# A change to a kernel

A Trainium2 kernel in raw Bass. Each change is traced through the code before it is run; then its result is given, and at the end why.

## The inputs

From the reference program:

~~~python
D_MODEL = 1024
BATCH = 1
SEQ = 256
DEPTH = 2
N_MIXERS = 2
N_HEADS = 4
QK_DIM = D_MODEL // (2 * N_HEADS)
V_DIM = D_MODEL // N_HEADS
CHUNK = 128
GATE_CAP = 15.0
CONV_WIDTH = 3
D_FF = 4 * D_MODEL
EPS = 1e-6
N_MLSTM_LAYERS = (DEPTH + 1) // 2
N_CONV_LAYERS = DEPTH // 2
QK_COLS = N_HEADS * QK_DIM
MLSTM_IN = 2 * QK_COLS + 2 * D_MODEL + 2 * N_HEADS
CONV_IN = 3 * D_MODEL
DEPTH_2 = 1
N_MEM = 256
D_MIX = D_MODEL
RET_WIDTH = D_MIX // 2
RET_HEADS = 4
RET_HEAD_DIM = RET_WIDTH // RET_HEADS
POOL_WIDTH = D_MIX - RET_WIDTH
POOL_WINDOWS = (2, 4, 8, 16)
POOL_GROUP = POOL_WIDTH // len(POOL_WINDOWS)
IN_COLS = 4 * RET_WIDTH + POOL_WIDTH
ROPE_BASE = 10000.0
XA_HEADS = 4
XA_HEAD_DIM = D_MODEL // XA_HEADS
D_FF_2 = ((8 * D_MODEL // 3 + 255) // 256) * 256
_drawn_inputs = setup_inputs
def setup_inputs(seed=0):
    out = dict(first_inputs(seed))
    for name, value in second_inputs(seed + 1).items():
        if name != "x":
            out[name + "_2"] = value
    return out
def setup_inputs(seed=0):
    import zlib
    import numpy as np
    out = dict(_drawn_inputs(seed))
    spreads = {}
    factors = {'mix_norm_g_2': 8.0,
     'ret_gn_g_2': 8.0,
     'pool_scale_2': 3.168,
     'xa_norm_g_2': 8.0,
     'mem_norm_g_2': 8.0,
     'ffn_norm_g_2': 8.0,
     'ffn_conv_b_2': 39.329}
    for name, (base, spread) in spreads.items():
        noise = np.random.default_rng([zlib.crc32(name.encode()), seed]).standard_normal(out[name].shape)
        drawn = base * np.exp(spread * noise) if base else spread * noise
        out[name] = __import__('jax').numpy.asarray(drawn.astype(out[name].dtype))
    for name, factor in factors.items():
        out[name] = (out[name] * factor).astype(out[name].dtype)
    return out
~~~

## The kernel

This version passes the check below. Parts that the changes do not touch are left out, as marked.

~~~python
import math
from contextlib import ExitStack
import numpy as np
import concourse.bass as bass
from concourse import mybir
P = 128
T = 256
TT = T // P
D = 1024
C = D // P
F1 = 4 * D
F2 = ((8 * D // 3 + 255) // 256) * 256
# ... lines 13 to 17 left out
XH = D // NH
# ... lines 19 to 26 left out
HL = 2
PHASES = [
    ("qk", 4, 4, "V"), ("v", 4, 4, "A"), ("o", 4, 4, "V"),
    ("out0", 4, 4, "A"), ("f4", 1, 1, "A"), ("f0", 1, 1, "V"), ("up0", 16, 16, "V"), ("down0", 16, 4, "A"), ("f1", 1, 1, "V"),
    ("cin", 12, 12, "AVV"), ("out1", 4, 4, "A"), ("f5", 1, 1, "A"), ("f2", 1, 1, "V"),
    ("up1", 16, 16, "V"), ("down1", 16, 4, "A"), ("f6", 1, 1, "A"), ("f3", 1, 1, "V"),
    ("rq", 4, 4, "V"), ("ru", 2, 2, "V"), ("rv", 2, 2, "A"), ("rg", 2, 2, "V"), ("out2", 4, 4, "V"),
    ("wq", 4, 4, "V"), ("f7", 1, 1, "A"), ("wo", 4, 4, "V"),
    ("fup", 2 * F2 // 256, 2 * F2 // 256, "V"), ("fdown", F2 // P // 2, 4, "V"),
]
SLAB0, GROUP0, DRAIN = {}, {}, []
_s = _g = 0
_count = {"A": 0, "V": 0}
for _name, _ns, _ng, _eng in PHASES:
    SLAB0[_name], GROUP0[_name] = _s, _g
    for _i in range(_ng):
        _e = _eng[_i % len(_eng)]
        _count[_e] += 1
        DRAIN.append((_e, _count[_e]))
    _s, _g = _s + _ns, _g + _ng
SLABS = _s
PCOL, _c = {}, 0
for _name, _n in [("g00", C), ("g01", C), ("g02", C), ("g03", C), ("g10", C), ("g11", C), ("g12", C), ("g13", C),
                  ("ghn", C), ("wconv", 3 * C), ("gmix", C), ("gret", NH), ("pscale", NH), ("gxa", C), ("gmem", C),
                  ("gffn", C), ("fw", 3 * 2 * F2 // P), ("fb", 2 * F2 // P), ("gfin", C), ("bgates", 2 * NH)]:
# ... lines 52 to 55 left out
FC = F2 // P
NORMS = ["pre", "pre", "post", "pre", "post", "pre", "post", "pre", "post", "pre", "pre", "pre", "last"]
def build(nc, xT, memT, pos, weights, wgate, params, poolw, tri, mask, select, decay, freq, recount, out):
# ... lines 59 to 61 left out
    with ctx:
# ... lines 63 to 72 left out
        def sem(name):
            return ctx.enter_context(nc.semaphore(name))
        raw = [sb(f"raw{i}", [P, SLAB], f32) for i in range(RAW)]
        wH = [sb(f"wH{i}", [P, SLAB], f32r) for i in range(HL)]
        wL = [sb(f"wL{i}", [P, SLAB], f32r) for i in range(HL)]
# ... lines 78 to 82 left out
        rtok = sb("rtok", [P, TT], f32)
# ... lines 84 to 90 left out
        ident = sb("ident", [P, P], f32)
        ones = sb("ones", [P, P], f32)
        Rs = sb("Rs", [P, T], f32)
# ... lines 94 to 99 left out
        sq = [squares[:, i, :, :] for i in range(4)]
# ... lines 101 to 118 left out
        hH = sb("hH", [P, F1 // P, T], f32r, at)
        hL = sb("hL", [P, F1 // P, T], f32r, at)
# ... lines 121 to 210 left out
        pn = ctx.enter_context(nc.psum_tensor("pn", [P, 512], f32))
        pa = ctx.enter_context(nc.psum_tensor("pa", [P, 512], f32))
        pb = ctx.enter_context(nc.psum_tensor("pb", [P, 512], f32))
        pc = ctx.enter_context(nc.psum_tensor("pc", [P, 512], f32))
        bank_of = (pb, pc, pn, pa)
        s_raw = [sem(f"raw_loaded{i}") for i in range(RAW)]
        s_hi, s_lo = sem("weights_hi"), sem("weights_lo")
        s_slab = sem("slab_done")
        s_half = sem("first_half_done")
        s_first = sem("first_half_loaded")
        s_group = sem("glu_group_done")
        s_drain = {"A": sem("drained_act"), "V": sem("drained_dve")}
        s_par, s_cst, s_mem = sem("params_loaded"), sem("ident_and_wgates_loaded"), sem("memory_loaded")
        s_x = [sem(f"x_loaded{i}") for i in range(4)]
        s_set, s_causal = sem("constants_set"), sem("masks_loaded")
        s_xnH, s_xn = sem("xn_hi"), sem("xn_ready")
        s_mmH, s_mm = sem("memory_hi"), sem("memory_ready")
        s_sq, s_sqa = sem("squares"), sem("squares_added")
        s_sum, s_ms, s_r, s_R = sem("sumsq"), sem("mean_sq"), sem("r_ready"), sem("R_done")
        s_Rs = sem("R_kept")
        s_t, s_xadd, s_xaddV = sem("y_scaled"), sem("x_added_pool"), sem("x_added_dve")
        s_dch, s_ach, s_pch = sem("dve_chain"), sem("act_chain"), sem("pool_chain")
        s_mixH, s_mix = sem("mix_hi"), sem("mix_ready")
        s_hs, s_hidH, s_hid = sem("hidden_squared"), sem("hidden_hi"), sem("hidden_ready")
        s_wgs, s_gates, s_gz, s_gt, s_gcap, s_sp = [sem("gates_" + n) for n in (
            "weights_gained", "multiplied", "biased", "tanh", "capped", "softplus")]
        s_cum, s_av, s_avT, s_mrow, s_mT, s_md, s_em = [sem("m_" + n) for n in (
            "log_sums", "a", "a_turned", "row_maxima", "maxima_turned", "minus_m", "exp_minus_m")]
        s_osig = sem("output_gate_sigmoid")
        s_S, s_darg, s_dexp, s_P, s_num, s_numk = [sem("head_" + n) for n in (
            "scores", "exponents", "decays", "probabilities", "numerator", "numerator_kept")]
        s_hms, s_hr, s_hn, s_hT, s_mixf = [sem("head_" + n) for n in ("mean_sq", "r", "normed", "turned", "gated")]
        s_u, s_cv, s_cf = [sem("conv_" + n) for n in ("input", "last_tap", "output")]
        s_pos, s_rc = sem("positions_loaded"), sem("retention_consts_loaded")
        s_trig, s_trigd = sem("angles_ready"), sem("sine_cosine")
        s_rot, s_ropc, s_rops, s_rqk = [sem("rotary_" + n) for n in ("halves_swapped", "cosine_part", "sine_part", "done")]
        s_rS, s_rs, s_rO, s_ro = [sem("ret_" + n) for n in ("scores", "decayed", "output", "output_kept")]
        s_rsum, s_rms, s_rr, s_rR, s_rscaled, s_rsg, s_ry = [sem("ret_" + n) for n in (
            "sumsq", "mean_sq", "r", "R", "scaled", "gate_silu", "gated")]
        s_pool, s_pw, s_pf = [sem("pool_" + n) for n in ("means", "multiplied", "scaled")]
        s_xs, s_xneg, s_xe, s_xpn, s_xT, s_xpT, s_xo = [sem("xa_" + n) for n in (
# ... lines 252 to 257 stand in the diff
            return par[:, PCOL[name] + i:PCOL[name] + i + n]
        def over_pair(ap):
            return ap.rearrange("p (a t) -> p a t", a=1).to_broadcast([P, 2, T])
        def slot(g):
            return po[g % 2]
        def kept_before(norm):
            pre = sum(k == "pre" for k in NORMS[:norm])
            return pre, norm - pre
        def squares_added(norm):
            pre, other = kept_before(norm)
            return 5 * pre + 3 * other
        def group_done(p):
            ends = [(2 * FC * (q + 1) - 1) % 16 for q in range(p + 1)]
            s = SLAB0["fdown"] + (2 * FC * (p + 1) - 1) // 16
            if ends[p] == 15:
                return s_slab, s + 1
            if ends[p] == 7:
                return s_half, s + 1
            return s_group, sum(e % 8 != 7 for e in ends)
        block = ctx.enter_context(nc.Block())
        @block.sync
        def _(sp):
            sp.dma_start(x[:, 0:2, :], xT[:, 0:2, :]).then_inc(s_x[0], 16)
            sp.dma_start(par[:, :], params).then_inc(s_par, 16)
# ... lines 282 to 287 left out
            for dst, src in [(ident[:, :], tri[1, :, :]), (wg[:, :, :], wgate)]:
# ... lines 289 to 303 left out
            sp.wait_ge(s_slab, SLAB0["f6"])
            for dst, src in [(decayt[:, :, :], decay), (poolwt[:, :, :], poolw), (recountt[:, :, :], recount)]:
                sp.dma_start(dst, src).then_inc(s_rc, 16)
            with sp.Fori(stop, SLABS // RAW) as i:
                for j in range(RAW):
                    load(i * RAW + j, j)
            for s in range(SLABS // RAW * RAW, SLABS):
                load(s, s % RAW)
            for p in range(4):
                if p < 3:
                    sp.wait_ge(s_outv, p + 1)
# ... lines 315 to 319 left out
        def _(pe):
            def weights_ready(s, half):
                pe.wait_ge(s_lo, s * 2 + half + 1)
            def slot_free(g):
                if g >= 2:
                    e, n = DRAIN[g - 2]
                    pe.wait_ge(s_drain[e], n)
            def products(psum, n, w, k, aH, aL, ac, start, stop):
                wc = slice(k * 256 + n * P, k * 256 + (n + 1) * P)
                pe.matmul(psum[:, n, 0:T], wH[w][:, wc], aH[:, ac, :], start=start, stop=False)
                pe.matmul(psum[:, n, 0:T], wH[w][:, wc], aL[:, ac, :], start=False, stop=False)
                return pe.matmul(psum[:, n, 0:T], wL[w][:, wc], aH[:, ac, :], start=False, stop=stop)
            def slab(s, w, psum, aH, aL, c0=0, first=True, last=True, ready=None, between={}):
                for k in range(8):
                    if k % 4 == 0:
                        weights_ready(s, k // 4)
                    if ready and k % 2 == 0:
                        pe.wait_ge(ready[0], ready[1] + k // 2 + 1)
                    for n in range(2):
                        mm = products(psum, n, w, k, aH, aL, c0 + k, first and k == 0, last and k == 7)
                    if k == 3:
                        mm.then_inc(s_half, 1)
                    if k in between:
                        between[k]()
                mm.then_inc(s_slab, 1)
            def slab_by_token(s, w, psum, aH, aL, between={}):
                for k in range(8):
                    if k % 4 == 0:
                        weights_ready(s, k // 4)
                    wc = slice(k * 256, k * 256 + 256)
                    for t in range(TT):
# ... lines 351 to 353 left out
                        mm = pe.matmul(psum[:, t, 0:256], aH[:, k, tc], wL[w][:, wc], start=False, stop=k == 7)
                    if k == 3:
                        mm.then_inc(s_half, 1)
                    if k in between:
                        between[k]()
                mm.then_inc(s_slab, 1)
            def phase_slab(name, i, aH, aL, by_token=False, ready=None, between={}):
                s, g = SLAB0[name] + i, GROUP0[name] + i
                slot_free(g)
                if by_token:
                    slab_by_token(s, s % HL, slot(g), aH, aL, between)
                else:
                    slab(s, s % HL, slot(g), aH, aL, ready=ready, between=between)
# ... lines 367 to 370 left out
            def norm_sums(n):
                if n:
                    pre, other = kept_before(n)
                    if NORMS[n - 1] == "pre":
                        pe.wait_ge(s_Rs, pre)
# ... lines 376 to 380 left out
                pe.wait_ge(s_sq, 4 * n + 4)
                for t in range(TT):
                    tc = slice(t * P, t * P + P)
                    squared = [sq[0][:, 0, tc]]
                    if NORMS[n] != "pre":
                        squared += [sq[3][:, 0, tc], sq[3][:, 1, tc]]
                    for k, chunk in enumerate(squared):
                        mm = pe.matmul(pn[:, t:t + 1], chunk, ones[:, 0:1], start=k == 0, stop=k == len(squared) - 1)
                mm.then_inc(s_sum, 1)
            def norm_spread(n):
# ... lines 391 to 393 left out
                r = rmem if n == 1 else rtok
                for t in range(TT):
                    mm = pe.matmul(pn[:, 128 + t * P:128 + (t + 1) * P], r[:, t:t + 1].to_broadcast([P, P]), ident[:, :],
                                   start=True, stop=True)
                mm.then_inc(s_R, 1)
            def norm(n):
                return {2: lambda: norm_sums(n), 5: lambda: norm_spread(n)}
            def scores(h):
                bank, row = (pc, pn) if h % 2 else (pa, pb)
# ... lines 403 to 410 left out
            def numerator(h):
                pe.wait_ge(s_P, NH)
                pe.wait_ge(s_drain["A"], h + 1)
# ... lines 414 to 421 left out
            def turn_head(h):
                pe.wait_ge(s_hn, h + 1)
                if h == 0:
                    pe.wait_ge(s_Rs, 2)
                else:
                    pe.wait_ge(s_mixf, h)
                for e in range(2):
                    for t in range(TT):
                        mm = pe.transpose(pn[:, e * T + t * P:e * T + t * P + P],
                                          hn[h % 2][:, t, e * P:(e + 1) * P], ident[:, :])
                mm.then_inc(s_hT, 1)
            def gates(t, chunks):
                pe.wait_ge(s_wgs, 1)
                for k in chunks:
                    mm = pe.matmul(pa[:, t * 8:t * 8 + 8], x[:, k, t * P:(t + 1) * P], wgs[:, k, :], start=k == 0, stop=k == C - 1)
                if t == TT - 1 and k == C - 1:
                    mm.then_inc(s_gates, 1)
            def log_sums():
# ... lines 440 to 442 left out
                pe.matmul(pa[:, 0:NH], trit[:, :], softp[:, 0, :], start=True, stop=True)
                pe.matmul(pa[:, NH:2 * NH], trit[:, :], softp[:, 1, :], start=True, stop=False)
                pe.matmul(pa[:, NH:2 * NH], ones[:, :], softp[:, 0, :], start=False, stop=True).then_inc(s_cum, 1)
            def turn_a():
                pe.wait_ge(s_av, 1)
                for t in range(TT):
                    mm = pe.transpose(pb[0:NH, t * P:(t + 1) * P], av[:, t, :], ident[:, :])
                mm.then_inc(s_avT, 1)
            def turn_maxima():
                pe.wait_ge(s_mrow, 1)
                pe.wait_ge(s_Rs, 1)
                for t in range(TT):
                    mm = pe.transpose(pn[:, t * NH:(t + 1) * NH], mrow[0][:, P + t * P:P + (t + 1) * P], ident[0:NH, 0:NH])
                mm.then_inc(s_mT, 1)
            def first_scores():
                pe.wait_ge(s_drain["V"], 4)
# ... lines 459 to 461 left out
            for _ in range(14):
                pe.matmul(pn[:, 0:P], ones[:, :], ones[:, :], start=True, stop=True)
# ... lines 464 to 485 left out
            def mlp(layer, feed, n_norm, names):
                up, down = f"up{layer}", f"down{layer}"
                s0, g0 = SLAB0[up], GROUP0[up]
                d0 = DRAIN[g0][1]
# ... lines 490 to 492 left out
                with pe.Fori(0, 3) as i:
                    for j in range(4):
                        pe.wait_ge(s_drain["V"], i * 4 + (d0 + 4 + j - 2))
                        slab(i * 4 + (s0 + 4 + j), (s0 + j) % HL, slot(g0 + j), xnH, xnL)
                s0, g0 = SLAB0[down], GROUP0[down]
                d0 = DRAIN[g0][1]
                with pe.Fori(0, 2) as i:
                    for j in range(2):
                        slot_free(g0 + j)
                        pe.wait_ge(s_drain["A"], i * 2 + (d0 + j - 2))
                        for kk in range(4):
                            b = s0 + 4 * j + kk
                            slab(i * 8 + b, b % HL, slot(g0 + j), hH, hL, c0=8 * kk, first=kk == 0, last=kk == 3,
# ... lines 506 to 513 left out
            def ret_scores(h):
# ... lines 515 to 517 left out
                bank = pc if h % 2 else pa
                pe.matmul(bank[:, 0:T], rk[:, h, 0:P], rq[:, h, :], start=True, stop=True)
                pe.matmul(bank[:, T:T + P], rk[:, h, P:T], rq[:, h, P:T], start=True, stop=True).then_inc(s_rS, 1)
            def ret_values(h):
                pe.wait_ge(s_rs, h + 1)
                pe.wait_ge(s_drain["A"], DRAIN[GROUP0["rv"] + 1][1])
                if h == 1:
                    pe.wait_ge(s_rs, NH)
                if h == 2:
                    pe.wait_ge(s_Rs, kept_before(10)[0])
# ... lines 528 to 533 left out
            def pool_product(j):
# ... lines 535 to 540 left out
                for e in range(2):
                    mm = pe.matmul((pb if j else pa)[:, e * T:(e + 1) * T], poolwt[:, 2 * j + e, :], pooled[:, e, :], start=True, stop=True)
                mm.then_inc(s_pw, 1)
            def head_squares():
                pe.wait_ge(s_ro, NH)
                for h in range(NH):
                    for t in range(TT):
                        mm = pe.matmul(pn[:, h * TT + t:h * TT + t + 1], rosq[:, h, t * P:(t + 1) * P], ones[:, 0:1],
                                       start=True, stop=True)
                mm.then_inc(s_rsum, 1)
            def head_spread(h):
                pe.wait_ge(s_rr, 1)
                bank, c = pc if h >= 2 else pa, h % 2 * T
                for t in range(TT):
                    mm = pe.matmul(bank[:, c + t * P:c + (t + 1) * P], rr8[:, h, t:t + 1].to_broadcast([P, P]), ident[:, :],
                                   start=True, stop=True)
                mm.then_inc(s_rR, 1)
# ... lines 558 to 569 left out
            def xa_scores(h):
                pe.wait_ge(s_drain["V"], DRAIN[GROUP0["wq"] + h][1])
                bank = pn if h % 2 else pa
                if h == 0:
                    pe.wait_ge(s_drain["V"], DRAIN[GROUP0["f3"]][1])
                elif h == 1:
                    pe.wait_ge(s_Rs, kept_before(10)[0] + 1)
                else:
                    pe.wait_ge(s_xe, h - 1)
                for t in range(TT):
                    for c in range(2):
                        mm = pe.matmul(bank[:, t * T:(t + 1) * T], xq[h % 2][:, c, t * P:(t + 1) * P], memk[:, 2 * h + c, :],
                                       start=c == 0, stop=c == 1)
                mm.then_inc(s_xs, 1)
            def xa_turn(h):
# ... lines 585 to 587 left out
                for m in range(TT):
                    for t in range(TT):
                        mm = pe.transpose(pb[:, m * T + t * P:m * T + (t + 1) * P], xpn[h % 2][:, t, m * P:(m + 1) * P],
                                          ident[:, :])
                mm.then_inc(s_xT, 1)
            def xa_values(h):
                pe.wait_ge(s_xpT, h + 1)
                pe.wait_ge(s_drain["A"], DRAIN[GROUP0["f7" if h == 3 else "f6"]][1])
                if h:
                    pe.wait_ge(s_mix, 12 + h)
                for c in range(2):
                    for m in range(TT):
                        mm = pe.matmul(pc[:, c * T:(c + 1) * T], memv[:, m, h * XH + c * P:h * XH + (c + 1) * P],
                                       xpT[h % 2][:, m, :], start=m == 0, stop=m == 1)
                mm.then_inc(s_xo, 1)
            phase_slab("wq", 0, xnH, xnL, ready=(s_xn, 20))
            phase_slab("wq", 1, xnH, xnL, between=norm(10))
            phase_slab("wq", 2, xnH, xnL, between={0: lambda: xa_scores(0), 2: lambda: xa_scores(1)})
            phase_slab("wq", 3, xnH, xnL, between={1: lambda: xa_turn(0), 3: lambda: xa_scores(2), 4: lambda: xa_values(0),
                                                   6: lambda: xa_turn(1)})
            fill(7, {1: lambda: xa_scores(3), 2: lambda: xa_values(1), 4: lambda: xa_turn(2), 6: lambda: xa_values(2)})
            for i in range(4):
                phase_slab("wo", i, mixH, mixL, ready=(s_mix, 12) if i == 0 else None,
                           between={0: lambda: xa_turn(3), 2: lambda: xa_values(3)} if i == 0 else {})
            s0, g0 = SLAB0["fup"], GROUP0["fup"]
            d0 = DRAIN[g0][1]
            phase_slab("fup", 0, xnH, xnL, ready=(s_xn, 24))
            phase_slab("fup", 1, xnH, xnL, between=norm(11))
            with pe.Fori(0, (FT // 2 - 2) // 4) as i:
                for j in range(4):
                    pe.wait_ge(s_drain["V"], i * 4 + (d0 + j))
                    slab(i * 4 + (s0 + 2 + j), (s0 + j) % HL, slot(g0 + j), xnH, xnL)
# ... lines 620 to 626 stand in the diff
                        if at_ % 8 == 0:
                            weights_ready(s, at_ // 8)
                        if g == 0 and k % 2 == 0 and n == 0:
                            pe.wait_ge(s_f, k // 2 + 1)
                        mm = products(slot(g0 + g), n, s % HL, at_ // 2, hH, hL, k, k == 0, k == FC - 1)
                        if at_ == 7:
                            mm.then_inc(s_half, 1)
                        elif at_ == 15:
# ... lines 635 to 640 stand in the diff
        def _(act):
            def split(b, i=None, turns=0, halves=(0, 1)):
                if i is None and b >= SLABS:
                    return
                loaded = 16 * (b // RAW + 1)
                for half in halves:
                    if b == 0 and half == 0:
                        act.wait_ge(s_first, 16)
                    else:
                        act.wait_ge(s_raw[b % RAW], loaded if i is None else i * (16 * turns // RAW) + loaded)
                    if b >= HL:
                        act.wait_ge((s_half, s_slab)[half], b - 1 if i is None else i * turns + (b - 1))
                    hs = slice(half * HALF, (half + 1) * HALF)
                    act.activation(wH[b % HL][:, hs], raw[b % RAW][:, hs], ACT.Copy).then_inc(s_hi, 1)
            chain = [0]
            def link(instruction):
                chain[0] += 1
                instruction.then_inc(s_ach, 1)
                act.wait_ge(s_ach, chain[0])
            def feed_hi(p, gain, ready):
                act.wait_ge(*ready)
                for c in (2 * p, 2 * p + 1):
                    act.activation(xnH[:, c, :], x[:, c, :], ACT.Identity, scale=col(gain, c)).then_inc(s_xnH, 1)
            def feed_squares(p):
                act.activation(sq[p], x[:, 2 * p:2 * p + 2, :], ACT.Square).then_inc(s_sq, 1)
# ... lines 666 to 668 left out
            def mem_pair(p):
                act.wait_ge(s_mem, 16)
                act.wait_ge(s_sum, 1)
                for c in (2 * p, 2 * p + 1):
                    act.activation(memH[:, c, :], mem[:, c, :], ACT.Identity, scale=col("gmem", c)).then_inc(s_mmH, 1)
                act.activation(sq[p], mem[:, 2 * p:2 * p + 2, :], ACT.Square).then_inc(s_sq, 1)
            def keep_R(n, dst):
                act.wait_ge(s_R, n + 1)
                act.activation(dst, pn[:, 128:128 + T], ACT.Copy).then_inc(s_Rs, 1)
            def group(name, i):
                act.wait_ge(s_slab, SLAB0[name] + i + 1)
                return slot(GROUP0[name] + i)
            def keep_values(name, i, dst, r, norm_done):
                psum = group(name, i)
                act.wait_ge(s_r, norm_done)
                for t in range(TT):
                    k = act.activation(dst(t), psum[:, t, 0:256], ACT.Identity, scale=r[:, t:t + 1])
                k.then_inc(s_drain["A"], 1)
            def keep_y(psum, g, gain):
                act.activation(squares[:, g, :, :], psum[:, :, 0:T], ACT.Square).then_inc(s_sq, 1)
                for e in range(2):
                    if isinstance(g, int):
                        dst, by = y[:, 2 * g + e, :], col(gain, 2 * g + e)
                    else:
                        dst, by = y[:, bass.ts(g * 2 + e, 1), :], par[:, bass.ts(g * 2 + (PCOL[gain] + e), 1)]
                    k = act.activation(dst, psum[:, e, 0:T], ACT.Identity, scale=by)
                k.then_inc(s_drain["A"], 1)
            def mix_hi(src, pair, done):
                act.wait_ge(*done)
                act.activation(mixH[:, 2 * pair:2 * pair + 2, :], src, ACT.Copy).then_inc(s_mixH, 1)
            act.wait_ge(s_set, 1)
            act.activation(warm[:, :], ones[:, 0:1], ACT.Square)
# ... lines 701 to 709 left out
            keep_R(0, Rs[:, :])
# ... lines 711 to 713 left out
            act.activation(gt[:, :, :], gz[:, :, :], ACT.Tanh, scale=1.0 / CAP).then_inc(s_gt, 1)
            act.wait_ge(s_gcap, 1)
            link(act.activation(fexp[:, :, :], gcap[:, :, NH:2 * NH], ACT.Exp, scale=-1.0))
# ... lines 717 to 721 left out
            def keep_vx(h):
                keep_values("v", h, lambda t: vx[:, t, h, 0:VD], rtok, 1)
# ... lines 724 to 727 left out
            def gate_o(i):
                act.wait_ge(s_drain["V"], DRAIN[GROUP0["o"] + i][1])
                act.activation(sigo[:, 2 * i:2 * i + 2, :], sigo[:, 2 * i:2 * i + 2, :], ACT.Sigmoid).then_inc(s_osig, 1)
            def keep_numerator(h):
# ... lines 732 to 736 left out
                for t, bank in enumerate((pc, pb)):
                    act.activation(num[h % 2][:, t, :], bank[:, 0:VD + 1], ACT.Copy)
                    k = act.activation(junk[:, :], bank[:, 0:VD], ACT.Square, accum_out=ssq[:, h, t:t + 1])
# ... lines 740 to 760 left out
            keep_R(1, Rm[:, :])
# ... lines 762 to 800 left out
            def mlp(layer, gain, n_norm):
                up, down = f"up{layer}", f"down{layer}"
                s0 = SLAB0[up]
                d0 = DRAIN[GROUP0[up]][1]
                def square(n, i=None):
                    def at(v, m=4):
                        return v if i is None else i * m + v
                    act.wait_ge(s_drain["V"], at(d0 + n))
                    act.activation(hsq[n % 2][:, :, :], hrelu[n % 2][:, :, :], ACT.Square).then_inc(s_hs, 1)
                    act.wait_ge(s_hs, at(16 * layer + n + 1))
                    dst = hH[:, 2 * n:2 * n + 2, :] if i is None else hH[:, bass.ts(i * 4 + n, 2), :]
                    act.activation(dst, hsq[n % 2][:, :, :], ACT.Copy).then_inc(s_hidH, 1)
                for n in range(4):
                    split(s0 + n + 2)
                    if n == 0:
                        keep_R(n_norm, Rs[:, :])
# ... lines 817 to 827 left out
                with act.Fori(0, 2) as i:
                    for j in range(2):
                        for kk in range(4):
                            b = s0 + 4 * j + kk
                            split(b + 2, i, 8, halves=(0,))
                            if kk == 3:
                                act.wait_ge(s_slab, i * 8 + (b + 1))
                                keep_y(slot(GROUP0[down] + j), i * 2 + j, gain)
# ... lines 836 to 841 left out
            for i in range(12):
                split(c0 + i + 2)
                if i == 0:
                    keep_R(5, Rs[:, :])
                j = i // 3
                if i % 3 == 0:
                    psum = group("cin", i)
                    if j:
                        act.wait_ge(s_drain["V"], DRAIN[GROUP0["cin"] + i - 2][1])
                    act.activation(csb[:, :, :], psum[:, :, 0:T], ACT.Copy).then_inc(s_drain["A"], 1)
                elif i % 3 == 1:
                    act.wait_ge(s_u, j + 1)
                    for e in range(2):
                        k = act.activation(conv[:, e, :], upad[:, e, 2:], ACT.Identity, scale=col("wconv", 2 * C + 2 * j + e))
# ... lines 856 to 863 left out
            for i in range(4):
                split(r0 + i + 2)
                if i == 0:
                    keep_R(9, Rs[:, :])
                act.wait_ge(s_drain["V"], DRAIN[GROUP0["rq"] + i][1])
# ... lines 869 to 871 left out
                act.activation(rot[0:64, :, :], src[64:128, :, :], ACT.Copy, scale=-1.0)
                act.activation(rot[64:128, :, :], src[0:64, :, :], ACT.Copy).then_inc(s_rot, 1)
            def keep_o(h):
                act.wait_ge(s_rO, h + 1)
                act.activation(ro[:, h, :], bank_of[h][:, 0:T], ACT.Copy)
                act.activation(rosq[:, h, :], bank_of[h][:, 0:T], ACT.Square).then_inc(s_ro, 1)
            def silu_g(i):
                act.wait_ge(s_drain["V"], DRAIN[GROUP0["rg"] + i][1])
                act.activation(rsg[:, 2 * i:2 * i + 2, :], rsg[:, 2 * i:2 * i + 2, :], ACT.Silu).then_inc(s_rsg, 1)
            def pool_out(j):
# ... lines 882 to 884 left out
                for e in range(2):
                    k = act.activation(yret[:, e, :], (pb if j else pa)[:, e * T:(e + 1) * T], ACT.Identity, scale=col("pscale", 2 * j + e))
# ... lines 887 to 891 left out
            for i in range(2):
                split(u0 + i + 4)
                keep_values("rv", i, lambda t: rv[:, t, i * 256:(i + 1) * 256], rtok, 10)
# ... lines 895 to 904 left out
            def residual(name):
                return lambda p: (s_drain["V"], DRAIN[GROUP0[name] + p][1])
# ... lines 907 to 909 left out
            def softmax(h):
# ... lines 911 to 913 left out
                bank = pn if h % 2 else pa
                for t in range(TT):
                    k = act.activation(xp[h % 2][:, t, :], bank[:, t * T:(t + 1) * T], ACT.Exp, scale=XH ** -0.5,
# ... lines 917 to 920 left out
            def keep_turned(h):
# ... lines 922 to 924 left out
                act.activation(xpT[h % 2][:, :, :], pb[:, :].rearrange("p (m t) -> p m t", m=TT), ACT.Copy).then_inc(s_xpT, 1)
            q0 = SLAB0["wq"]
            split(q0 + 2)
            keep_R(10, Rs[:, :])
# ... lines 929 to 949 left out
            s0, d0 = SLAB0["fup"], DRAIN[GROUP0["fup"]][1]
            side = [cgate, cval]
            wcol, bcol = PCOL["fw"] + 2 * FT, PCOL["fb"]
            def taps(n, i=None):
                def at(v, m=4):
                    return v if i is None else i * m + v
                act.wait_ge(s_drain["V"], at(d0 + n))
# ... lines 957 to 961 left out
                for e in range(2):
# ... lines 963 to 967 left out
                    k = act.activation(side[n % 2][:, e, :], apad[n % 2][:, e, 2:], ACT.Identity, scale=w, bias=b)
                k.then_inc(s_fc, 1)
            def behind(n, i=None):
# ... lines 971 to 975 left out
                else:
                    m = n // 2
                    act.wait_ge(s_fh, at(m + 1, 2))
                    dst = hH[:, 2 * m:2 * m + 2, :] if i is None else hH[:, bass.ts(i * 2 + m, 2), :]
                    act.activation(dst, cval[:, :, :], ACT.Copy).then_inc(s_fH, 1)
            split(s0 + 2)
            keep_R(11, Rs[:, :])
            taps(0)
            split(s0 + 3)
            behind(0)
            taps(1)
            with act.Fori(0, (FT // 2 - 2) // 4) as i:
                for j in range(4):
                    split(s0 + 4 + j, i, 4)
                    behind(1 + j, i)
                    taps(2 + j, i)
            def last_squares(p):
                feed_squares(p)
                for c in (2 * p, 2 * p + 1):
                    k = act.activation(y[:, c, :], x[:, c, :], ACT.Identity, scale=col("gfin", c))
                k.then_inc(s_gained, 1)
            s0 = SLAB0["fdown"]
            behind(FT // 2 - 1)
            for s in range(s0 + 2, SLABS):
                split(s)
                for p in range(4):
# ... lines 1002 to 1009 stand in the diff
            chain = [0]
            def link(instruction):
                chain[0] += 1
                instruction.then_inc(s_dch, 1)
                dve.wait_ge(s_dch, chain[0])
            def split(b, i=None, turns=0, halves=(0, 1)):
                if i is None and b >= SLABS:
                    return
                for half in halves:
                    hs = slice(half * HALF, (half + 1) * HALF)
                    dve.wait_ge(s_hi, 2 * b + half + 1 if i is None else i * (2 * turns) + (2 * b + half + 1))
                    dve.tensor_tensor(wL[b % HL][:, hs], raw[b % RAW][:, hs], wH[b % HL][:, hs].bitcast(f32), ALU.subtract)\
                        .then_inc(s_lo, 1)
            def feed_pair(n, p, gain):
                for c in (2 * p, 2 * p + 1):
                    dve.wait_ge(s_xnH, C * n + c + 1)
                    k = dve.scalar_tensor_tensor(xnL[:, c, :], x[:, c, :], col(gain, c), xnH[:, c, :].bitcast(f32),
                                                 ALU.mult, ALU.subtract)
                k.then_inc(s_xn, 1)
            def mem_pair(p):
                for c in (2 * p, 2 * p + 1):
                    dve.wait_ge(s_mmH, c + 1)
                    k = dve.scalar_tensor_tensor(memL[:, c, :], mem[:, c, :], col("gmem", c), memH[:, c, :].bitcast(f32),
                                                 ALU.mult, ALU.subtract)
                k.then_inc(s_mm, 1)
            def mean_square(n):
                dve.wait_ge(s_sum, n + 1)
                dve.tensor_scalar(ms[:, :], pn[:, 0:TT], 1.0 / D, EPS, ALU.mult, ALU.add).then_inc(s_ms, 1)
            def group(name, i):
                dve.wait_ge(s_slab, SLAB0[name] + i + 1)
                return slot(GROUP0[name] + i)
            def keep(name, i, dst, R=None):
                psum = group(name, i)
                dve.tensor_tensor(dst, psum[:, :, 0:T], over_pair(Rs[:, :] if R is None else R), ALU.mult)\
                    .then_inc(s_drain["V"], 1)
# ... lines 1045 to 1064 left out
            dve.tensor_tensor(wgs[:, :, :], wg[:, :, :],
                              col("g00", 0, C).rearrange("p (c o) -> p c o", o=1).to_broadcast([P, C, 2 * NH]), ALU.mult)\
                .then_inc(s_wgs, 1)
            split(2, halves=(1,))
            dve.wait_ge(s_Rs, 1)
# ... lines 1070 to 1072 left out
            for t in range(TT):
                k = dve.scalar_tensor_tensor(gz[:, t, :], pa[:, t * 8:t * 8 + 8], rtok[:, t:t + 1], col("bgates", 0, 2 * NH),
                                             ALU.mult, ALU.add)
# ... lines 1076 to 1083 left out
            sums = pa[:, 0:TT * NH].rearrange("p (t h) -> p t h", t=TT)
            dve.tensor_copy(nb[:, :, :], sums)
            dve.wait_ge(s_gcap, 1)
            dve.tensor_tensor(av[:, :, :], gcap[:, :, 0:NH], sums, ALU.add).then_inc(s_av, 1)
# ... lines 1088 to 1101 left out
            def exponents(h):
# ... lines 1103 to 1105 left out
                row = pn if h % 2 else pb
                dve.tensor_tensor(dargs[:, 0:T], maskt[:, :], row[:, 0:T], ALU.subtract)
                dve.tensor_tensor(dargs[:, T:T + P], maskt[:, 0:P], row[:, P:T], ALU.subtract).then_inc(s_darg, 1)
            def probabilities(h):
                dve.wait_ge(s_dexp, h + 1)
                dve.scalar_tensor_tensor(prob[h][:, :], (pc if h % 2 else pa)[:, 0:T + P], QK ** -0.5, dexp[:, :], ALU.mult, ALU.mult)\
                    .then_inc(s_P, 1)
            def normalise(h):
# ... lines 1114 to 1121 left out
                dve.tensor_scalar(hms[:, h, :], hms[:, h, :], EPS, None, ALU.add).then_inc(s_hms, 1)
# ... lines 1123 to 1129 left out
            def gated(h):
# ... lines 1131 to 1134 left out
                for e in range(2):
                    k = dve.scalar_tensor_tensor(mixf[:, e, :], pn[:, e * T:(e + 1) * T], col("ghn", 2 * h + e),
# ... lines 1137 to 1140 left out
            def fill_keys(h):
                dve.wait_ge(s_Rs, 2)
# ... lines 1143 to 1147 left out
            dve.tensor_tensor(mdiff[:, :, :], nb[:, :, :], pn[:, 0:TT * NH].rearrange("p (t h) -> p t h", t=TT), ALU.subtract)\
# ... lines 1149 to 1187 left out
            def boundary(n, post, filler, feeds, gain, key):
# ... lines 1189 to 1195 left out
                dve.wait_ge(s_R, n + 1)
                def scale(p):
                    ys = y[:, 2 * p:2 * p + 2, :]
                    dve.tensor_tensor(ys, ys, over_pair(pn[:, 128:128 + T]), ALU.mult).then_inc(s_t, 1)
                def add(p):
                    dve.wait_ge(s_t, 4 * post + p + 1)
                    xs, ys = x[:, 2 * p:2 * p + 2, :], y[:, 2 * p:2 * p + 2, :]
                    dve.tensor_tensor(xs, xs, ys, ALU.add).then_inc(s_xaddV, 1)
                scale(0)
                add(0)
                scale(1)
                scale(2)
                feed_pair(feeds, 0, gain)
                scale(3)
                add(2)
# ... lines 1211 to 1219 left out
            def norm_and_split(n, s):
# ... lines 1221 to 1223 left out
                dve.wait_ge(s_Rs, kept_before(n)[0] + 1)
            def mlp(layer, n_norm):
                up, down = f"up{layer}", f"down{layer}"
                s0 = SLAB0[up]
                def hidden(n, i=None):
                    dve.wait_ge(s_hidH, 16 * layer + n + 1 if i is None else i * 4 + (16 * layer + n + 1))
                    hs = slice(2 * n, 2 * n + 2) if i is None else bass.ts(i * 4 + n, 2)
                    dve.tensor_tensor(hL[:, hs, :], hsq[n % 2][:, :, :], hH[:, hs, :].bitcast(f32), ALU.subtract)\
                        .then_inc(s_hid, 1)
                def relu(n, i=None):
                    dve.wait_ge(s_slab, s0 + n + 1 if i is None else i * 4 + (s0 + n + 1))
                    dve.scalar_tensor_tensor(hrelu[n % 2][:, :, :], slot(GROUP0[up] + n)[:, :, 0:T], 0.0, over_pair(Rs[:, :]),
                                             ALU.max, ALU.mult).then_inc(s_drain["V"], 1)
# ... lines 1237 to 1259 left out
            dve.tensor_tensor(R2[:, :], Rs[:, :], Rs[:, :], ALU.mult)
# ... lines 1261 to 1263 left out
            for i in range(12):
                j = i // 3
                if i % 3 == 1:
                    psum = group("cin", i)
                    dve.wait_ge(s_drain["A"], DRAIN[GROUP0["cin"] + i - 1][1])
                    if j:
                        dve.wait_ge(s_u, j)
                    dve.tensor_tensor(cx[:, :, :], psum[:, :, 0:T], csb[:, :, :], ALU.mult).then_inc(s_drain["V"], 1)
                    dve.wait_ge(s_drain["V"], DRAIN[GROUP0["cin"] + i][1])
                    dve.tensor_tensor(upad[:, :, 2:], cx[:, :, :], over_pair(R2[:, :]), ALU.mult).then_inc(s_u, 1)
# ... lines 1274 to 1279 left out
                if i % 3 == 1:
                    dve.wait_ge(s_cv, j + 1)
                    for tap in (1, 0):
                        for e in range(2):
                            k = dve.scalar_tensor_tensor(conv[:, e, :], upad[:, e, tap:tap + T], col("wconv", tap * C + 2 * j + e),
                                                         conv[:, e, :], ALU.mult, ALU.add)
                        link(k)
                if i % 3 == 2:
                    dve.wait_ge(s_drain["V"], DRAIN[GROUP0["cin"] + i][1])
# ... lines 1289 to 1301 left out
            for i in range(4):
# ... lines 1303 to 1306 left out
                dve.wait_ge(s_drain["V"], DRAIN[GROUP0["rq"] + i][1])
# ... lines 1308 to 1311 left out
                dve.tensor_tensor(ropc[:, :, :], dst, over_pair(cost[:, :]), ALU.mult).then_inc(s_ropc, 1)
            def decayed(h):
                dve.wait_ge(s_rS, h + 1)
                dve.wait_ge(s_rc, 48)
                bank = pc if h % 2 else pa
                dve.tensor_tensor(rs[h][:, 0:T], bank[:, 0:T], decayt[:, h, :], ALU.mult)
                dve.tensor_tensor(rs[h][:, T:T + P], bank[:, T:T + P], decayt[:, h, 0:P], ALU.mult).then_inc(s_rs, 1)
            def ret_scaled(hp):
                bank = pc if hp else pa
                dve.wait_ge(s_rR, 2 * hp + 2)
                for e in range(2):
                    k = dve.scalar_tensor_tensor(ro[:, 2 * hp + e, :], ro[:, 2 * hp + e, :], col("gret", 2 * hp + e),
# ... lines 1324 to 1350 left out
            dve.tensor_scalar(rms8[:, :, :], pn[:, 0:NH * TT].rearrange("p (h t) -> p h t", h=NH), 1.0 / RH, EPS, ALU.mult,
                              ALU.add).then_inc(s_rms, 1)
# ... lines 1353 to 1362 left out
            def residual(name, i):
                psum = group(name, i)
                dve.tensor_tensor(x[:, 2 * i:2 * i + 2, :], x[:, 2 * i:2 * i + 2, :], psum[:, :, 0:T], ALU.add)\
                    .then_inc(s_drain["V"], 1)
# ... lines 1367 to 1370 left out
            def row_max(h):
                dve.wait_ge(s_xs, h + 1)
                bank = pn if h % 2 else pa
# ... lines 1374 to 1385 left out
            def keep_query(h):
# ... lines 1387 to 1389 left out
                dve.tensor_tensor(xq[h % 2][:, :, :], psum[:, :, 0:T], over_pair(Rs[:, :]), ALU.mult).then_inc(s_drain["V"], 1)
# ... lines 1391 to 1420 left out
            s0, d0 = SLAB0["fup"], DRAIN[GROUP0["fup"]][1]
            side = [cgate, cval]
            def scaled(n, i=None):
                def at(v):
                    return v if i is None else i * 4 + v
                dve.wait_ge(s_slab, at(s0 + n + 1))
                dve.tensor_tensor(apad[n % 2][:, :, 2:], slot(GROUP0["fup"] + n)[:, :, 0:T], over_pair(Rs[:, :]), ALU.mult)\
                    .then_inc(s_drain["V"], 1)
            def convolve(n, i=None):
# ... lines 1430 to 1432 left out
                for tap in (1, 0):
                    for e in range(2):
                        t = PCOL["fw"] + tap * FT + 2 * n + e
                        w = par[:, t:t + 1] if i is None else par[:, bass.ts(i * 8 + t, 1)]
                        c = side[n % 2][:, e, :]
                        k = dve.scalar_tensor_tensor(c, apad[n % 2][:, e, tap:tap + T], w, c, ALU.mult, ALU.add)
                    k.then_inc(s_fcd, 1)
                    if tap:
                        dve.wait_ge(s_fcd, at(2 * n + 1, 8))
            for a in apad:
                k = dve.memset(a[:, :, 0:2], 0.0)
            link(k)
            norm_and_split(11, s0 + 2)
            scaled(0)
            convolve(0)
            scaled(1)
            split(s0 + 3)
            convolve(1)
            with dve.Fori(0, (FT // 2 - 2) // 4) as i:
                for j in range(4):
                    scaled(2 + j, i)
                    split(s0 + 4 + j, i, 4)
                    convolve(2 + j, i)
# ... lines 1456 to 1472 stand in the diff
            def link(instruction):
                chain[0] += 1
                instruction.then_inc(s_pch, 1)
                pool.wait_ge(s_pch, chain[0])
            def add_squares(n):
                for p in (1, 2):
                    pool.wait_ge(s_sq, 4 * n + p + 1)
                    if p == 2:
                        pool.wait_ge(s_sqa, squares_added(n) + 1)
                    pool.tensor_tensor(sq[0], sq[0], sq[p], ALU.add).then_inc(s_sqa, 1)
                pool.wait_ge(s_sqa, squares_added(n) + 2)
                pool.tensor_tensor(sq[0][:, 0, :], sq[0][:, 0, :], sq[0][:, 1, :], ALU.add).then_inc(s_sqa, 1)
                if NORMS[n] == "pre":
                    pool.wait_ge(s_sq, 4 * n + 4)
                    for e in range(2):
                        pool.wait_ge(s_sqa, squares_added(n) + 3 + e)
                        pool.tensor_tensor(sq[0][:, 0, :], sq[0][:, 0, :], sq[3][:, e, :], ALU.add).then_inc(s_sqa, 1)
            def factor(n):
                r = rmem if n == 1 else rtok
                pool.wait_ge(s_ms, n + 1)
                pool.tensor_tensor(r[:, :], ms[:, :], minus_half[:, 0:TT], ALU.pow).then_inc(s_r, 1)
            def norm(n):
                add_squares(n)
                factor(n)
            def add_to_x(n):
                for p in (1, 3):
                    pool.wait_ge(s_t, 4 * n + p + 1)
                    xs = x[:, 2 * p:2 * p + 2, :]
                    pool.tensor_tensor(xs, xs, y[:, 2 * p:2 * p + 2, :], ALU.add).then_inc(s_xadd, 1)
            def angles():
# ... lines 1503 to 1511 left out
                for turns in (0.25, 0.0):
                    whole = sint
                    link(pool.tensor_scalar(whole[:, :], ang[:, :], 1 / two_pi, turns, ALU.mult, ALU.add))
                    link(pool.tensor_scalar(whole[:, :], whole[:, :], big, None, ALU.add))
# ... lines 1516 to 1521 left out
                link(pool.tensor_scalar(turn[:, :], turn[:, :], math.pi / 2, 3.1415925, ALU.add, ALU.min))
# ... lines 1523 to 1536 left out
            for i in range(4):
# ... lines 1538 to 1541 left out
                pool.tensor_tensor(rops[:, :, :], rot[:, :, :], over_pair(sint[:, :]), ALU.mult).then_inc(s_rops, 1)
                pool.wait_ge(s_rops, i + 1)
                pool.wait_ge(s_ropc, i + 1)
                pool.tensor_tensor(dst, ropc[:, :, :], rops[:, :, :], ALU.add).then_inc(s_rqk, 1)
            pool.wait_ge(s_rqk, 4)
            for j in range(2):
                pool.wait_ge(s_drain["V"], DRAIN[GROUP0["ru"] + j][1])
# ... lines 1549 to 1551 left out
                for e in range(2):
                    w = WINDOWS[2 * j + e]
                    src, back, k = upl[j][:, e, :], 1, 0
                    while back < w:
                        link(pool.tensor_tensor(sl[k][:, PADW:], src[:, PADW:], src[:, PADW - back:PADW - back + T], ALU.add))
# ... lines 1557 to 1566 left out
            def product(m, i=None):
# ... lines 1568 to 1574 left out
                pool.tensor_tensor(hL[:, hs, :], cval[:, :, :], hH[:, hs, :].bitcast(f32), ALU.subtract).then_inc(s_f, 1)
# ... lines 1576 to 1580 left out
            pool.wait_ge(s_Rs, kept_before(13)[0] + 1)
            pool.wait_ge(s_gained, 4)
            pool.tensor_tensor(y[:, 6:8, :], y[:, 6:8, :], over_pair(Rs[:, :]), ALU.mult).then_inc(s_outp, 1)
# ... lines 1584 to 1654 left out
~~~

## The check

Each version is built for the chip and then run in the instruction-level simulator with its race detector on. The run must end, and the outputs must be finite and agree with the reference within bounds. A version can fail by a data race, a semaphore race, a deadlock, NaN or inf, wrong values, a read of memory that it has not written, or a refusal by the build. The simulator fills memory that was never written with NaN and refuses most reads of bytes that still belong to an earlier tile.

## Change 1, to the kernel above

~~~diff
--- before.py
+++ after.py
@@ -252,6 +252,7 @@
             "scores", "minus_max", "exp", "normed", "turned", "turned_kept", "output")]
         s_fc, s_fcd, s_fs, s_fh, s_fH, s_f = [sem("glu_" + n) for n in (
             "last_tap", "other_taps", "silu", "product", "hi", "ready")]
+        s_lastn, s_lastx = sem("last_group_first_half_done"), sem("last_chunks_added")
         s_gained = sem("output_gained")
         s_outv, s_outp, s_out = sem("output_ready_dve"), sem("output_ready_pool"), sem("output_stored")
         def col(name, i=0, n=1):
@@ -620,7 +621,7 @@
             s0, g0 = SLAB0["fdown"], GROUP0["fdown"]
             for g in range(4):
                 slot_free(g0 + g)
-                for k in range(FC):
+                for k in range(FC - 8 if g == 3 else FC):
                     for n in range(2):
                         tile = (g * FC + k) * 2 + n
                         s, at_ = s0 + tile // 16, tile % 16
@@ -635,6 +636,13 @@
                             mm.then_inc(s_slab, 1)
                         elif k == FC - 1 and n == 1:
                             mm.then_inc(s_group, 1)
+            s = SLABS - 1
+            for n in range(2):
+                for k in range(8):
+                    if n == 0 and k % 4 == 0:
+                        weights_ready(s, k // 4)
+                    mm = products(slot(g0 + 3), n, s % HL, k, hH, hL, FC - 8 + k, False, k == 7)
+                mm.then_inc(s_slab if n else s_lastn, 1)
             norm_sums(12)
             norm_spread(12)
         @block.scalar
@@ -1002,8 +1010,14 @@
                     if (44 * (p + 1) - 1) // 16 == s - 2 - s0:
                         act.wait_ge(s_drain["V"], DRAIN[GROUP0["fdown"] + p][1])
                         last_squares(p)
-            act.wait_ge(s_drain["V"], DRAIN[GROUP0["fdown"] + 3][1])
-            last_squares(3)
+            for e in range(2):
+                act.wait_ge(s_lastx, e + 1)
+                c = 6 + e
+                k = act.activation(sq[3][:, e, :], x[:, c, :], ACT.Square)
+                if e:
+                    k.then_inc(s_sq, 1)
+                k = act.activation(y[:, c, :], x[:, c, :], ACT.Identity, scale=col("gfin", c))
+            k.then_inc(s_gained, 1)
             keep_R(12, Rs[:, :])
         @block.vector
         def _(dve):
@@ -1456,17 +1470,20 @@
             s0 = SLAB0["fdown"]
             for s in range(s0 + 2, SLABS + 2):
                 split(s)
-                for p in range(4):
+                for p in range(3):
                     if (44 * (p + 1) - 1) // 16 == s - 2 - s0:
                         dve.wait_ge(*group_done(p))
                         xs = x[:, 2 * p:2 * p + 2, :]
                         dve.tensor_tensor(xs, xs, slot(GROUP0["fdown"] + p)[:, :, 0:T], ALU.add).then_inc(s_drain["V"], 1)
+            for e in range(2):
+                dve.wait_ge(*((s_slab, SLABS) if e else (s_lastn, 1)))
+                dve.tensor_tensor(x[:, 6 + e, :], x[:, 6 + e, :], slot(GROUP0["fdown"] + 3)[:, e, 0:T], ALU.add).then_inc(s_lastx, 1)
             mean_square(12)
-            dve.wait_ge(s_Rs, kept_before(13)[0] + 1)
+            dve.wait_ge(s_R, 13)
             for p in range(3):
                 dve.wait_ge(s_gained, p + 1)
                 ys = y[:, 2 * p:2 * p + 2, :]
-                dve.tensor_tensor(ys, ys, over_pair(Rs[:, :]), ALU.mult).then_inc(s_outv, 1)
+                dve.tensor_tensor(ys, ys, over_pair(pn[:, 128:128 + T]), ALU.mult).then_inc(s_outv, 1)
         @block.gpsimd
         def _(pool):
             chain = [0]
~~~

### Trace

1. The hunks.
- Hunk 1: new semaphores `s_lastn`, `s_lastx`.
- Hunk 2 (PE): group `g == 3` of `fdown` runs `FC - 8` chunks instead of `FC`.
- Hunk 3 (PE): the last 8 chunks run with `n` outermost, weight index `k`, into `slot(g0 + 3)`. They increment `s_lastn` (n=0) and `s_slab` (n=1).
- Hunk 4 (ACT): `last_squares(3)` becomes a per-chunk loop waiting on `s_lastx`; it touches `sq[3]`, `y`, `s_sq`, `s_gained`.
- Hunk 5 (DVE): the residual add of group 3 is split per chunk. The final scaling waits on `s_R` 13 instead of `s_Rs`, and reads `pn[:, 128:128 + T]` (PSUM) instead of `Rs`.

2. Constants. F2 = ((2730 + 255) // 256) * 256 = 2816, so FC = 22. `fdown` has 22 // 2 = 11 slabs, s0 to s0+10 = SLABS-1. Tiles number 4 * 22 * 2 = 176 = 11 * 16, which agrees.

3. Hunk 2, group 3 by hand. `tile = (66 + k) * 2 + n`.
- k=0: tiles 132, 133, slab s0+8, `at_` 4, 5.
- k=6: tile 144, slab s0+9, `at_` 0.
- k=13: tiles 158, 159, `at_` 14, 15. Tile 159 increments `s_slab`, bringing it to s0+10 = SLABS-1.
The cut falls exactly at a slab boundary. Dropped with the old tail: the two `weights_ready` waits, the `s_half` increment at tile 167 and the `s_slab` increment at tile 175. `s_group` came from groups ending at 43 % 16 = 11 and 131 % 16 = 3, so it is untouched.

4. Is the lost `s_half` increment (value SLABS) awaited? ACT's `split(b)` waits `b - 1` with b < SLABS, at most SLABS-2. `group_done(1)`: 87 % 16 = 7, s = s0+5, wait `s_half >= s0+6`, given in the retained loop. No printed wait needs SLABS on `s_half`.

5. Hunk 3, operands. Before, tile `160 + 2k' + n` used weight index `at_ // 2` = k' and activation chunk 14 + k'. Now the index is `k` and the chunk is `FC - 8 + k` = 14..21, the same pairing. `weights_ready(s, 0)` comes before k=0 and `weights_ready(s, 1)` before k=4 of n=0. The n=1 pass follows both waits in PE's stream. `start=False` continues the accumulation that k=0 of group 3 opened, and `stop` falls on k=7 for each n. `s_slab` reaches SLABS at the end of n=1, so the count is as before.

6. Hunk 5, first add against PE's n=1 pass. DVE reads `slot(...)[:, 0, 0:T]` after `s_lastn >= 1`, while PE is still writing `[:, 1, 0:T]`. Do the two share a bank? The declaration of `po` is left out. The printed `products` gives indirect evidence. At k=0 it issues `start=True` for n=0, then `start=True` for n=1, then accumulates n=0 at k=1. The Trainium skill, page "PSUM — Partial Sum Buffer", states that a first matmul clears the written-bits of its whole bank, so a shared bank would overwrite n=0's partial sum. Correct sums under this interleaving need one bank per n. Six other banks' worth of counting fits: four named tensors plus 2 slots * 2 banks = 8. On that reading the read and the writes are in different banks. The e=1 add waits `s_slab >= SLABS`, attached to the final matmul.

7. Hunk 5, order on `x[:, 6:8]`. Earlier readers of these chunks fed norm 11 and `xnH`/`xnL`, which PE consumed before `fdown`, and the adds come after PE's `s_lastn`. `s_drain["V"]` loses its last increment. Its only printed waiter, ACT's `DRAIN[GROUP0["fdown"] + 3]` wait, is removed in hunk 4. `slot_free(g0 + 3)` needs group 1 only.

8. Hunk 4. ACT waits `s_lastx >= 1`, then `>= 2`; DVE alone increments it, once per chunk, in its FIFO queue. `s_sq` gains one at e=1, total 4 * 12 + 4 = 52, which matches `norm_sums(12)`. `s_gained` gains one, total 4, which matches Pool's wait. The e=0 writes precede those increments on the same engine. The store of p=3 in the sync loop has its wait left out; the diff does not alter `s_outp`.

9. Hunk 5, the moved read of `pn`. The writer is `norm_spread(12)`, whose last matmul increments `s_R`. Thirteen norms (0..12) give `s_R` = 13, so the wait is met and the bytes 128..384 are written first. The operand is legal: one PSUM input, fp32, `ys` in SBUF. The `s_gained >= p + 1` waits are already met, since `last_squares(0..2)` ran long before norm 12.

10. Who else touches `pn` at that moment? ACT's last line is still `keep_R(12, Rs[:, :])`: `act.wait_ge(s_R, n + 1)` = 13, then `act.activation(dst, pn[:, 128:128 + T], ACT.Copy)`. `pn` is `[P, 512]` fp32, exactly one 2 KiB bank, and both reads cover all 128 partitions. Both engines are released by the same increment of `s_R` to 13. The removed line `dve.wait_ge(s_Rs, kept_before(13)[0] + 1)` was the one that put DVE behind ACT's copy. With 8 "pre" norms it waited for 9, the increment of `keep_R(12)`. After the change no DVE wait follows ACT's copy: `s_gained` is incremented before `keep_R(12)`, so it orders nothing here. No ACT wait follows DVE's three multiplies either.

11. Does read against read count? The same PSUM page states that two engines on one bank and quadrant at once raise a collision, ScalarE read with VectorE read included, and that colliding readers mostly get wrong data. The other DVE read of the slice `pn[:, 128:128 + T]`, `scale(p)` in `boundary`, belongs to the post norms. The printed `keep_R` calls are for norms 0, 1, `n_norm`, 5, 9, 10, 11 and 12, and their count of 9 on `s_Rs` shows none for a post norm. So this pairing is new: DVE's `ys * pn` and ACT's copy of `pn` into `Rs` are unordered on one bank.

12. Weighing. Counts, waits and operands in hunks 2 to 4 close, with no deadlock or wrong index found. The DVE read of n=0 beside PE's n=1 writes conflicts only if `po` packs both halves in one bank, which step 6 argues against; were it so, it would come earlier and be of the same kind. The unordered ACT and DVE reads of `pn` exist on every schedule. The remaining doubt is whether the detector flags a read-read bank pair. The forecast is a PSUM bank conflict on `pn` at the final norm.

Verdict before the run: it fails with a data race (chance of passing: 25 in 100).

### Result

The version failed with a data race.

~~~text
PsumBankConflict: PSUM bank conflict (core 0): DVE READ(pn) and the earlier Activation READ(pn) both use PSUM bank 4, partitions 0-31, and nothing orders them: the earlier instruction is Activation instruction #731 and engine DVE is only synchronized with Activation instructions through #729.
Prior Instruction I-8455 : ACT Activation wait:S[R_done]>=13 out=[dt.float32@Rs_72_set:[[256, 128], [1, 256]]] in=[dt.float32@pn_set+128:[[512, 128], [1, 256]], 0, 1, 0] func=ActivationFunctionType.Copy  update:S[R_kept]++1
Current Instruction I-10021 : DVE TensorTensor wait:S[output_gained]>=1 out=[dt.float32@y_75_set:[[2048, 128], [1, 512]]] in=[dt.float32@y_75_set:[[2048, 128], [1, 512]], dt.float32@pn_set+128:[[512, 128], [0, 2], [1, 256]]] op=AluOpType.mult  update:S[output_ready_dve]++1
~~~

## Trying a fix

Steps 10 and 11 found this: ACT's `keep_R(12)` copy (#731, `R_done` >= 13) and DVE's first `ys` multiply (I-10021) read `pn`, bank 4. DVE is synchronized only through #729. While both read `pn`, one reader must wait; holding ACT keeps the change's early DVE start.

~~~diff
--- before.py
+++ after.py
@@ -1019,4 +1019,5 @@
                 k = act.activation(y[:, c, :], x[:, c, :], ACT.Identity, scale=col("gfin", c))
             k.then_inc(s_gained, 1)
+            act.wait_ge(s_outv, 3)
             keep_R(12, Rs[:, :])
         @block.vector
~~~

DVE alone increments `s_outv`, once per multiply, so at 3 all its `pn` reads have completed before ACT's copy starts. No cycle appears: the multiplies need `s_R` at 13 and `s_gained` up to 3, and ACT gives its four `s_gained` increments before the new wait. Pool's multiply still follows `s_Rs`, only later. The remaining risk is a second fault hidden behind this message, in the left-out output stores or the group 3 tail; it looks small. Chance of passing: 91 in 100.

The patched version passed the check.

The run confirms that the race is gone and that no deadlock followed; the patched version was not run on a chip. The patch cures the fault: each of the three multiplies reads `pn`, so the wait for 3 is no larger than needed. It gives up overlap between those multiplies and Pool's, which now starts after them and ACT's copy. That DVE alone increments `s_outv` rests partly on left-out lines.

## Why change 1 failed

The rule comes from the message and from the Trainium skill, page "PSUM — Partial Sum Buffer": two engines may not use one bank and quadrant at once, read against read included. That page reports a hardware error and mostly wrong data for colliding readers on trn2, so a chip would be harmed whenever the two reads overlap (not run). Before the change DVE read `Rs` in SBUF, behind a wait that the copy itself supplied.

The trace in hindsight. Step 10 decided it: both engines released by `s_R` at 13, and the `s_Rs` wait for 9 removed; step 11 supplied the rule.

Step 6 says "Six other banks' worth of counting fits"; the count is four named banks plus four for the slots, 8 in all.

Step 9 calls the range "bytes 128..384"; these are fp32 columns 128 to 383, not bytes. Step 6 rested on the unprinted `po`, step 8 on an unprinted store wait. The result settles that the detector flags read against read. The patched version still releases the first add on `s_lastn` alone, which does not order it against PE's n=1 writes. The simulator raised no conflict there, which bears out step 6's reading of one bank per n.

To carry over. When a read moves from an SBUF copy back to the PSUM bank it was copied from, list every access to that bank by another engine that nothing orders against the moved read, such as one released by the same producer semaphore. A ScalarE read and a VectorE read of one bank and quadrant need an order between them; without one they must use separate banks or separate quadrants.
